# A change to a kernel

A Trainium2 kernel in Tile. Each change is traced through the code before it is run; then its result is given, and at the end why.

## The inputs

From the reference program:

~~~python
D_MODEL = 1024
BATCH = 1
SEQ = 512
DEPTH = 2
DEC_BATCH = 1
DEC_SEQ = 512
PAST_LEN = 128
PLE_DIM = 256
GRID_W = 64
N_BRANCH = 4
BRANCH_W = D_MODEL // 2
RET_HEADS = 4
RET_QK = BRANCH_W // (2 * RET_HEADS)
RET_V = BRANCH_W // RET_HEADS
RET_CHUNK = 128
ROPE_BASE = 10000.0
NAT_HEADS = 8
NAT_HD = BRANCH_W // NAT_HEADS
NAT_WIN_ROWS = 8
NAT_WIN_COLS = 16
LRU_BLOCKS = 8
LRU_BW = BRANCH_W // LRU_BLOCKS
LRU_CONV = 4
LRU_C = 8.0
HGRN_HEADS = 4
HGRN_DK = BRANCH_W // HGRN_HEADS
HGRN_DV = BRANCH_W // HGRN_HEADS
HGRN_CHUNK = 32
EPS = 1e-6
IN_SPLIT_SIZES = (
    RET_HEADS * RET_QK, RET_HEADS * RET_QK, RET_HEADS * RET_V, BRANCH_W,
    BRANCH_W, BRANCH_W, BRANCH_W, BRANCH_W,
    BRANCH_W, BRANCH_W,
    HGRN_HEADS * HGRN_DK, HGRN_HEADS * HGRN_DK, HGRN_HEADS * HGRN_DK,
    HGRN_HEADS * HGRN_DV, BRANCH_W,
)
W_IN = sum(IN_SPLIT_SIZES)
IN_SPLIT_POINTS = tuple(int(c) for c in np.cumsum(IN_SPLIT_SIZES)[:-1])
F32 = jnp.float32
~~~

The reference program's inputs, by name, type and shape:

~~~text
x_prompt: float32 [1, 512, 1024]
x_sample: float32 [1, 512, 1024]
p_prompt: float32 [2, 1, 512, 256]
p_sample: float32 [2, 1, 512, 256]
norm_mix: float32 [2, 1024]
w_in: float32 [2, 1024, 7168]
ret_decay_logit: float32 [2, 2, 4]
nat_rpb: float32 [2, 8, 15, 31]
lru_conv_w: float32 [2, 4, 512]
lru_conv_b: float32 [2, 512]
lru_wa: float32 [2, 2, 8, 64, 64]
lru_ba: float32 [2, 2, 512]
lru_wx: float32 [2, 2, 8, 64, 64]
lru_bx: float32 [2, 2, 512]
lru_lambda: float32 [2, 2, 512]
hgrn_lb_logits: float32 [2, 2, 512]
hgrn_norm: float32 [2, 512]
w_branch: float32 [2, 4, 512, 1024]
w_merge: float32 [2, 4, 1024, 1024]
w_out: float32 [2, 1024, 1024]
ple_norm: float32 [2, 1024]
w_ple_gate: float32 [2, 1024, 1024]
w_ple_proj: float32 [2, 256, 1024]
final_norm: float32 [1024]
~~~

## The kernel

This version passes the check below. Parts that the changes do not touch are left out, as marked.

~~~python
import itertools
from contextlib import ExitStack
import numpy as np
import concourse.bass as bass
import concourse.tile as tile
from concourse import bacc, mybir
from concourse.bass_utils import run_bass_kernel_spmd
F32 = mybir.dt.float32
F32R = mybir.dt.float32r
U8 = mybir.dt.uint8
AF = mybir.ActivationFunctionType
ALU = mybir.AluOpType
# ... lines 13 to 15 left out
P = 128
T = 512
DM = 1024
KD = 8
DEPTH = 2
EPS = 1e-6
END = object()
SPLIT = np.cumsum([0, 256, 256, 512, 512, 512, 512, 512, 512, 512, 512, 512, 512, 512, 512, 512])
(C_RQ, C_RK, C_RV, C_RG, C_NQ, C_NK, C_NV, C_NG, C_LX, C_LG, C_HQ, C_HFF, C_HFB, C_HI, C_HG) = [
    int(c) for c in SPLIT[:-1]]
# ... lines 26 to 30 left out
        for base in (C_HQ, C_HFF, C_HFB, C_HG):
# ... lines 32 to 34 left out
    for base, n in ((C_RQ, 2), (C_RK, 2), (C_RG, 4)):
# ... lines 36 to 62 left out
VOFF = {}
# ... lines 64 to 75 left out
class Trunk:
    def __init__(self, ctx, tc, io, order, dbg=None):
        self.tc = tc
        self.nc = tc.nc
        self.io = io
        self.order = order
        self.dbg = dbg or {}
        self.sb = ctx.enter_context(tc.tile_pool(name="sb", bufs=1))
# ... lines 84 to 92 stand in the diff
        return self.sb.tile([P, 4, T], dt, tag="b8", name=name, bufs=5)
    def m2(self, name):
        return self.sb.tile([P, T], F32, tag="m2", name=name, bufs=8)
    def tiny(self, name, w=4):
        return self.sb.tile([P, w], F32, tag=f"tiny{w}", name=name, bufs=6)
    def mm(self, name):
        return self.ps.tile([P, T], F32, tag="mm", name=name, bufs=4)
    def co(self, name):
        return self.ps.tile([P, T], F32, tag="co", name=name, bufs=4)
    @staticmethod
    def view(t, off, dims):
        ap = t[:] if not isinstance(t, bass.AP) else t
        return bass.AP(ap.tensor, ap.offset + off, [list(ap.ap[0])] + [list(d) for d in dims])
    def setup(self):
        nc, sb, io = self.nc, self.sb, self.io
# ... lines 108 to 112 left out
        self.ident = const("ident", [P, P], io["ident"])
# ... lines 114 to 116 left out
        self.lvl = sb.tile([P, 5, P], U8, tag="lvl", name="lvl")
# ... lines 118 to 122 left out
        V = nc.vector
        vec = self.vec
        def keep(name, w):
            return sb.tile([P, w], F32, tag=name, name=name)
# ... lines 127 to 129 left out
        V.tensor_scalar(out=ax, in0=x, scalar1=-1.0, scalar2=None, op0=ALU.mult)
        V.tensor_tensor(out=ax, in0=ax, in1=x, op=ALU.max)
# ... lines 132 to 136 left out
        V.tensor_scalar(out=q, in0=u, scalar1=2.0 / 17.0, scalar2=None, op0=ALU.mult)
        for n in range(7, 0, -1):
            V.scalar_tensor_tensor(out=q, in0=q, scalar=2.0 / (2 * n + 1), in1=u, op0=ALU.add, op1=ALU.mult)
        V.scalar_tensor_tensor(out=q, in0=q, scalar=2.0, in1=s, op0=ALU.add, op1=ALU.mult)
        V.tensor_scalar(out=sp, in0=x, scalar1=-1.0, scalar2=0.0, op0=ALU.mult, op1=ALU.max)
        V.tensor_add(sp, sp, q)
        self.cA = keep("cA", 16)
        V.tensor_scalar(out=self.cA, in0=sp[:, 0:16], scalar1=-4.0, scalar2=None, op0=ALU.mult)
        self.lgam = keep("lgam", 16)
        V.tensor_scalar(out=self.lgam, in0=sp[:, 16:32], scalar1=-1.0, scalar2=None, op0=ALU.mult)
        lo = VOFF["lb"]
        a0, a1 = vec[:, lo:lo + 8], vec[:, lo + 8:lo + 16]
        mx, e0, e1, rs, lb = keep("lb_m", 8), keep("lb_e0", 8), keep("lb_e1", 8), keep("lb_r", 8), keep("lb_v", 16)
        V.tensor_tensor(out=mx, in0=a0, in1=a1, op=ALU.max)
# ... lines 151 to 162 left out
        V.tensor_scalar(out=self.fa, in0=lb, scalar1=-0.5, scalar2=0.5, op0=ALU.mult, op1=ALU.add)
        V.tensor_scalar(out=self.fb, in0=lb, scalar1=0.5, scalar2=0.5, op0=ALU.mult, op1=ALU.add)
        V.tensor_scalar(out=self.ka, in0=self.fa, scalar1=0.5, scalar2=None, op0=ALU.mult)
        V.tensor_scalar(out=self.nka, in0=self.fa, scalar1=-0.5, scalar2=None, op0=ALU.mult)
# ... lines 167 to 173 left out
        self.R = [sb.tile([P, 4], F32, tag=f"R{g}", name=f"R{g}") for g in range(2)]
        self.bd = sb.tile([P, 16, 64], F32, tag="bd", name="bd")
    def vcol(self, name, l, i):
        o = (VOFF[name] if l is None else VOFF[(name, l)]) + i
        return self.vec[:, o:o + 1]
    def split(self, src, hi, lo, scale=1.0):
        nc = self.nc
        nc.scalar.activation(hi, src, AF.Copy, scale=scale)
# ... lines 182 to 186 left out
    def weights(self, l, unit):
        nc, sb = self.nc, self.sb
        i = UIDX[unit]
        raw = sb.tile([P, DM], F32, tag="wr", name=f"wr{i}", bufs=3)
        nc.sync.dma_start(out=raw, in_=self.io["wu"][l, i])
        hi = sb.tile([P, DM], F32R, tag="wh", name=f"wh{i}", bufs=2)
        lo = sb.tile([P, DM], F32R, tag="wl", name=f"wl{i}", bufs=2)
        self.split(raw, hi[:], lo[:])
        return hi, lo
    def mm3(self, out, wh, wl, xh, xl, start, stop):
        t = self.nc.tensor
# ... lines 198 to 210 stand in the diff
        for q in range(4):
            wh, wl = self.weights(l, ("v", base, q))
            for kk in range(2):
                k = 2 * q + kk
                w = slice(512 * kk, 512 * kk + 512)
# ... lines 216 to 223 stand in the diff
        out["V"] = V
        yield
    def rcol(self, sq, n, r):
        nc = self.nc
        c1 = self.co("ss")
        for c in range(4):
            nc.tensor.matmul(c1[:, c:c + 1], lhsT=sq[:, 128 * c:128 * c + 128], rhs=self.ones, start=True, stop=True)
        ms = self.tiny("ms")
        nc.vector.tensor_scalar(out=ms, in0=c1[:, 0:4], scalar1=1.0 / n, scalar2=EPS, op0=ALU.mult, op1=ALU.add)
        nc.gpsimd.tensor_tensor(out=r, in0=ms, in1=self.mhalf, op=ALU.pow)
    def rrow(self, r):
        c2 = self.co("rr")
        for c in range(4):
            self.nc.tensor.matmul(c2[:, 128 * c:128 * c + 128], lhsT=r[:, c:c + 1].to_broadcast([P, P]),
                                  rhs=self.ident, start=True, stop=True)
        return c2
    def rinv(self, sq, n):
        r = self.tiny("rt")
        self.rcol(sq, n, r)
        return self.rrow(r)
    def sumsq(self, acc, x, first, eng=None):
        nc = self.nc
        if first:
            nc.scalar.activation(acc, x, AF.Square)
        else:
# ... lines 249 to 262 stand in the diff
        t = self.s2("ot")
        if gain is None:
# ... lines 265 to 273 stand in the diff
        return b
    def x_src(self, g, l, m):
        return self.io["xT"][g, m] if l == 0 else self.x1[g][m]
    def norm_input(self, g, eng=None):
        acc = self.s2("acc")
        for m in range(8):
            x = self.s2("xin")
            self.nc.sync.dma_start(out=x, in_=self.io["xT"][g, m])
            self.sumsq(acc, x, m == 0, eng)
            yield
        self.rcol(acc, DM, self.R[g])
        yield
    def make_h(self, g, l):
        nc = self.nc
        r = self.rrow(self.R[g])
        for k in range(KD):
            x = self.s2("xh")
            nc.sync.dma_start(out=x, in_=self.x_src(g, l, k))
            nc.vector.scalar_tensor_tensor(out=x, in0=x, scalar=self.vcol("mix", l, k), in1=r, op0=ALU.mult,
                                           op1=ALU.mult)
            self.split(x, self.hh[:, k], self.hl[:, k])
# ... lines 295 to 306 stand in the diff
            nc.vector.tensor_scalar(out=f[:, i], in0=th, scalar1=self.fa[:, c:c + 1], scalar2=self.fb[:, c:c + 1],
                                    op0=ALU.mult, op1=ALU.add)
            nc.vector.tensor_scalar(out=K[:, 1 - i], in0=th, scalar1=self.nka[:, c:c + 1],
                                    scalar2=self.ka[:, c:c + 1], op0=ALU.mult, op1=ALU.add)
            if i == 0:
                Q = self.k4("Q")
# ... lines 313 to 370 stand in the diff
                    d = c % 2
# ... lines 372 to 397 stand in the diff
                                            in1=view(tprev, 1, [[nblk, 2], [2, np_]]), op=ALU.mult)
# ... lines 399 to 413 stand in the diff
        cs = self.k4("cs")
        nc.sync.dma_start(out=cs[:, 0], in_=self.io["cos"])
        nc.sync.dma_start(out=cs[:, 1], in_=self.io["sin"])
# ... lines 417 to 423 stand in the diff
            sw = self.k4("sw")
            for b in range(4):
                nc.sync.dma_start(out=sw[32 * b:32 * b + 32], in_=raw[32 * (b ^ 1):32 * (b ^ 1) + 32])
            for i in range(2):
                nc.vector.tensor_mul(raw[:, i], raw[:, i], cs[:, 0])
                nc.gpsimd.tensor_mul(sw[:, i], sw[:, i], cs[:, 1])
                nc.vector.tensor_add(raw[:, i], raw[:, i], sw[:, i])
            out[nm] = raw
            yield
    def a_core(self, l, st, out):
        V, q, k = st["V"], st["q"], st["k"]
        dist = self.flat("dist", 896)
        self.nc.sync.dma_start(out=dist, in_=self.io["dist"])
        for n in range(4):
            yield from self.a_head(l, n, V, q, k, dist, out)
    def a_head(self, l, n, V, q, k, dist, out):
        nc = self.nc
        band = self.flat("band", 896)
        c0, c1 = 8 * l + n, 8 * l + 4 + n
        nc.vector.tensor_scalar(out=band, in0=dist, scalar1=self.lgam[:, c0:c0 + 1], scalar2=None, op0=ALU.mult)
        nc.vector.scalar_tensor_tensor(out=band, in0=dist, scalar=self.sp[:, 16 + c1:17 + c1], in1=band,
                                       op0=ALU.mult, op1=ALU.min)
        nc.scalar.activation(band, band, AF.Exp)
        nc.gpsimd.tensor_add(band[:, 384:512], band[:, 384:512], self.ident)
        yield
        S = self.b8("S")
        p0 = 64 * (n % 2)
        kt, qt = k[p0:p0 + 64, n // 2], q[p0:p0 + 64, n // 2]
        for c in range(4):
# ... lines 453 to 467 stand in the diff
        V = out["V"]
        vs = self.dr.tile([8, 64, T], F32, tag="vs", name="vs", bufs=2)
        nc.sync.dma_start(out=vs[:].rearrange("(c a) b f -> (a b) c f", a=2), in_=V)
        vsrc = []
        for b, ks in enumerate((0, 8, 24, 32)):
            if b % 2 == 0:
                t = self.b8("vb")
            for hf in range(2):
                nc.sync.dma_start(out=t[:, 2 * (b % 2) + hf], in_=vs[4 * hf:4 * hf + 4, ks:ks + 32, :])
            vsrc.append([t[:, 2 * (b % 2)], t[:, 2 * (b % 2) + 1]])
        out["v"] = vsrc
        for nm, base, scale in (("q", C_NQ, 0.125), ("k", C_NK, 1.0)):
            out[nm] = []
# ... lines 481 to 487 stand in the diff
                                         z[:].rearrange("p (r b i) -> p r b i", b=4, i=16), AF.Copy, scale=scale)
                else:
                    nc.scalar.activation(d, z, AF.Copy, scale=scale)
                yield
    def b_soft(self, l, h, q, k):
        nc = self.nc
        run = self.s2("run")
        nc.sync.dma_start(out=run[:, 0:489], in_=bass.AP(self.io["rpb"].tensor, (8 * l + h) * 945,
                                                         [[63, 8], [1, 16], [1, 489]]))
        bm = self.k4("bm")[:].rearrange("p a (b t) -> p (a b) t", t=256)
# ... lines 498 to 501 left out
        p0 = 64 * (h % 2)
        qh = q[h // 4][p0:p0 + 64, (h // 2) % 2]
        kh = k[h // 4][p0:p0 + 64, (h // 2) % 2].rearrange("p (r c) -> p r c", c=64)
        S = self.k4("S")
        Sv = S[:].rearrange("p a (b t) -> p (a b) t", t=256)
        for pr in range(2):
            ps = self.co("bs")
            for i in range(2):
                b = 2 * pr + i
                ks = (0, 8, 24, 32)[b]
                nc.tensor.matmul(ps[:, 256 * i:256 * i + 256], lhsT=qh[:, 128 * b:128 * b + 128],
                                 rhs=kh[:, :, ks:ks + 32], start=True, stop=True)
            nc.vector.tensor_tensor(out=S[:, pr], in0=ps, in1=bm[:, pr:pr + 2].rearrange("p a t -> p (a t)"),
                                    op=ALU.add)
        nm, sm = self.tiny("nm"), self.tiny("sm")
        nc.vector.tensor_reduce(out=nm, in_=Sv, axis=AX.X, op=ALU.max, negate=True)
        for b in range(4):
            nc.scalar.activation(Sv[:, b], Sv[:, b], AF.Exp, bias=nm[:, b:b + 1], accum_out=sm[:, b:b + 1])
        nc.vector.reciprocal(sm, sm)
# ... lines 521 to 550 stand in the diff
                                in1=gate[:].rearrange("p (r b i) -> p r b i", b=4, i=16), op=ALU.mult)
        out.append(self.out_pair(t, f"b{pair}"))
# ... lines 553 to 575 stand in the diff
                                    op1=ALU.add)
            for w, a, b in ((0, 2, 512), (1, 1, 512), (3, 0, 511)):
                nc.vector.scalar_tensor_tensor(out=x[:, a:b], in0=z[:, a + w - 2:b + w - 2], scalar=cw(w),
                                               in1=x[:, a:b], op0=ALU.mult, op1=ALU.add)
            yield
        out["X"] = X
    def c_tile(self, l, t, X, out):
        nc = self.nc
        xc = X[:, t]
        u, a, ix = self.k4("cu"), self.k4("ca"), self.k4("ci")
        for d in range(2):
            c = 4 * d + t
            pq = []
            for gt in range(2):
                ps = self.co("cg")
                for b in range(2):
                    r = slice(64 * b, 64 * b + 64)
                    nc.tensor.matmul(ps[r], lhsT=self.bd[r, 8 * d + 4 * gt + t], rhs=xc[r], start=True, stop=True,
                                     tile_position=(64 * b, 64 * b))
                pq.append(ps)
            tr, ti = self.s2("tr"), self.s2("ti")
# ... lines 597 to 601 left out
            nc.scalar.activation(u[:, d], a[:, d], AF.Square)
            nc.vector.scalar_tensor_tensor(out=u[:, d], in0=u[:, d], scalar=1.0, in1=tr, op0=ALU.add, op1=ALU.mult)
            nc.vector.scalar_tensor_tensor(out=ix[:, d], in0=ti, scalar=1.0, in1=xc, op0=ALU.add, op1=ALU.mult)
# ... lines 605 to 611 stand in the diff
        nc.vector.tensor_tensor_scan(out=hb[:, ::-1], data0=a[:, 1, ::-1], data1=ix[:, 1, ::-1], initial=0.0,
                                     op0=ALU.mult, op1=ALU.add)
        nc.gpsimd.tensor_add(hf, hf, hb)
        nc.vector.tensor_mul(hf, hf, gate)
        out.append(self.out_pair(hf, f"c{t}"))
        yield
    def merge(self, l, j, bo, first, last):
        nc = self.nc
        for mp in range(4):
            wh, wl = self.weights(l, ("br", j, mp))
            pj = []
            for i in range(2):
                ps = self.mm("bp")
                for k in range(4):
# ... lines 626 to 635 stand in the diff
                    self.mg[m] = self.m2("mg")
                    dst = self.mg[m]
                else:
                    dst = self.s2("mt")
                nc.vector.scalar_tensor_tensor(out=dst, in0=th, scalar=1.0, in1=pj[i], op0=ALU.add, op1=ALU.mult)
                if not first:
                    nc.gpsimd.tensor_add(self.mg[m], self.mg[m], dst)
                if last:
                    t = self.k4("mhl", F32R)
                    self.split(self.mg[m], t[:, 0], t[:, 1], 0.5)
                    self.mhl[m] = t
                yield
    def w_out(self, g, l, out):
        nc = self.nc
        xh, xl = [t[:, 0] for t in self.mhl], [t[:, 1] for t in self.mhl]
# ... lines 651 to 657 stand in the diff
            nc.vector.tensor_add(x, z, xo)
            out["x"].append(x)
            if m % 4 == 0:
                hi, lo = self.b8("h2h", F32R), self.b8("h2l", F32R)
            hi_, lo_ = hi[:, m % 4], lo[:, m % 4]
            gain = self.vcol("ple", l, m)
            nc.scalar.activation(hi_, x, AF.Copy, scale=gain)
            nc.vector.scalar_tensor_tensor(out=lo_, in0=x, scalar=gain, in1=hi_.bitcast(F32), op0=ALU.mult,
                                           op1=ALU.subtract)
            out["h"].append((hi_, lo_))
            self.sumsq(acc, x, m == 0)
            yield
    def ple(self, g, l, st):
        nc = self.nc
        xs = st["x"]
        pl = []
        for k in range(2):
            pt = self.s2("pin")
# ... lines 676 to 680 left out
        for i in range(2):
            wh, wl = self.weights(l, ("pp", i))
            for m in range(4):
                ps = self.mm("pp")
                for k in range(2):
                    c = slice(256 * m + 128 * k, 256 * m + 128 * k + 128)
                    self.mm3(ps, wh[:, c], wl[:, c], pl[k][:, 0], pl[k][:, 1], k == 0, k == 1)
                if m % 2 == 0:
                    t = self.k4("ppo")
# ... lines 690 to 700 stand in the diff
            nc.vector.scalar_tensor_tensor(out=th, in0=th, scalar=1.0, in1=pp[m], op0=ALU.add, op1=ALU.mult)
            nc.vector.scalar_tensor_tensor(out=xs[m], in0=th, scalar=0.5, in1=xs[m], op0=ALU.mult, op1=ALU.add)
            self.sumsq(acc, xs[m], m == 0)
            if l < DEPTH - 1:
# ... lines 705 to 717 stand in the diff
    def show(self, name, bo):
        if name in self.dbg:
            for n in range(4):
# ... lines 721 to 788 stand in the diff
    if u[0] == "v":
        return w["w_in"][l][256 * u[2]:256 * u[2] + 256, u[1]:u[1] + 512].reshape(2, 128, 512).transpose(1, 0, 2)
# ... lines 791 to 794 left out
    src = {"mg": lambda: w["w_merge"][l, u[1]], "wo": lambda: w["w_out"][l], "pg": lambda: w["w_ple_gate"][l]}[u[0]]()
    return src[:, 128 * u[-1]:128 * u[-1] + 128].reshape(8, 128, 128).transpose(1, 0, 2)
def _arrays(w):
# ... lines 798 to 838 left out
    for b, ks in ((0, 0), (1, 8), (3, 32)):
        ws = np.clip(16 * b + i - 8, 0, 48)
        cm.append(np.where((ks + j >= ws) & (ks + j < ws + 16), 0.0, -1e30))
    a["cmask"] = np.stack(cm, axis=1).astype(f)
    return {k: np.ascontiguousarray(v) for k, v in a.items()}
def build(nc, arrays, order=((0, 0), (1, 0), (0, 1), (1, 1)), dbg=()):
    io = {k: nc.dram_tensor(k, v.shape, mybir.dt.from_np(v.dtype), kind="ExternalInput").ap()
          for k, v in arrays.items()}
    io["yT"] = nc.dram_tensor("yT", (2, 8, P, T), F32, kind="ExternalOutput").ap()
# ... lines 848 to 854 stand in the diff
    nc = bacc.Bacc("TRN2", target_bir_lowering=False, num_devices=1)
    build(nc, arrays)
    r = run_bass_kernel_spmd(nc, [arrays], core_ids=[0])
    y = r.results[0]["yT"].reshape(2, DM, T)
    return (np.ascontiguousarray(y[0].T)[None], np.ascontiguousarray(y[1].T)[None])
~~~

## The check

Each version is built for the chip and then run in the instruction-level simulator with its race detector on. The run must end, and the outputs must be finite and agree with the reference within bounds. A version can fail by a data race, a semaphore race, a deadlock, NaN or inf, wrong values, a read of memory that it has not written, or a refusal by the build. The simulator fills memory that was never written with NaN and refuses most reads of bytes that still belong to an earlier tile. Tile gives a tile its slot at its first write; tiles of one tag take their slots in the order in which the code first writes them, while other ready work may be reordered; a deadlock over slots is found when the kernel is built. The race detector takes semaphore waits and drains, with what follows from them, as order. Queue order serves between TensorE's matmuls and transposes, except in the row-tile case below; on another engine it does not order a compute instruction's write after an earlier compute instruction's read, whatever the distance. It also counts as data races, when nothing orders them, two engines on one PSUM bank and 32-partition quadrant, reads included; two matmuls from different row tiles of one tiling mode into one bank and quadrant; and two Pool instructions in which different Q7 cores both read or both write the same 16 partitions, the cores being counted from each operand's start partition. A wait on an engine's compute instruction covers its earlier compute instructions. Most reads of SBUF or PSUM bytes last written under another tensor's name are refused, padding included.

## Change 1, to the kernel above

~~~diff
--- before.py
+++ after.py
@@ -84,9 +84,9 @@
         self.ps = ctx.enter_context(tc.tile_pool(name="ps", bufs=1, space=PSUM))
         self.dr = ctx.enter_context(tc.tile_pool(name="dr", bufs=1, space=DRAM))
     def s2(self, name):
-        return self.sb.tile([P, T], F32, tag="s2", name=name, bufs=9)
+        return self.sb.tile([P, T], F32, tag="s2", name=name, bufs=11)
     def k4(self, name, dt=F32):
-        return self.sb.tile([P, 2, T], dt, tag="k4", name=name, bufs=16)
+        return self.sb.tile([P, 2, T], dt, tag="k4", name=name, bufs=15)
     def flat(self, name, w):
         return self.k4(name)[:].rearrange("p a t -> p (a t)")[:, 0:w]
     def b8(self, name, dt=F32):
@@ -198,13 +198,15 @@
         t.matmul(out, lhsT=wh, rhs=xh, start=start, stop=False)
         t.matmul(out, lhsT=wh, rhs=xl, start=False, stop=False)
         t.matmul(out, lhsT=wl, rhs=xh, start=False, stop=stop)
-    def ztile(self, l, unit, xh=None, xl=None):
+    def ztile(self, l, unit, xh=None, xl=None, bank=None):
         wh, wl = self.weights(l, unit)
-        ps = self.mm("z")
+        ps = (bank or self.mm)("z")
         for k in range(KD):
             h, lo = (self.hh[:, k], self.hl[:, k]) if xh is None else (xh[k], xl[k])
             c = slice(128 * k, 128 * k + 128)
             self.mm3(ps, wh[:, c], wl[:, c], h, lo, k == 0, k == KD - 1)
+            if k == KD // 2 - 1:
+                yield
         return ps
     def vproj(self, l, base, out):
         ps = [self.mm(f"v{c}") for c in range(4)]
@@ -216,8 +218,8 @@
                 for c in range(4):
                     t = slice(128 * c, 128 * c + 128)
                     self.mm3(ps[c], self.hh[:, k, t], self.hl[:, k, t], wh[:, w], wl[:, w], k == 0, k == KD - 1)
-            if q < 3:
-                yield
+                if k < KD - 1:
+                    yield
         V = self.b8("V")
         for c in range(4):
             self.nc.scalar.activation(V[:, c], ps[c], AF.Copy)
@@ -249,14 +251,21 @@
             s = self.s2("sq")
             nc.scalar.activation(s, x, AF.Square)
             (eng or nc.gpsimd).tensor_tensor(out=acc, in0=acc, in1=s, op=ALU.add)
-    def silu2(self, ps, name):
-        nc = self.nc
+    def whole(self, gen):
+        try:
+            while True:
+                next(gen)
+        except StopIteration as e:
+            return e.value
+    def silu2(self, l, unit, name):
+        nc = self.nc
+        ps = self.whole(self.ztile(l, unit, bank=self.co))
         th = self.s2("th")
         nc.scalar.activation(th, ps, AF.Tanh, scale=0.5)
         g = self.s2(name)
         nc.vector.scalar_tensor_tensor(out=g, in0=th, scalar=1.0, in1=ps, op0=ALU.add, op1=ALU.mult)
         return g
-    def finish_head(self, o, gate, gain, name):
+    def finish_head(self, o, gate, gain, name, out):
         nc = self.nc
         sq = self.s2("osq")
         nc.scalar.activation(sq, o, AF.Square)
@@ -265,9 +274,13 @@
             nc.vector.tensor_mul(t, o, gate)
         else:
             nc.vector.scalar_tensor_tensor(out=t, in0=o, scalar=gain, in1=gate, op0=ALU.mult, op1=ALU.mult)
-        r = self.rinv(sq, 128)
-        nc.vector.tensor_mul(t, t, r)
-        return self.out_pair(t, name)
+        yield
+        r = self.tiny("rt")
+        self.rcol(sq, 128, r)
+        yield
+        nc.vector.tensor_mul(t, t, self.rrow(r))
+        out.append(self.out_pair(t, name))
+        yield
     def out_pair(self, t, name):
         b = self.k4("bo" + name, F32R)
         self.split(t, b[:, 0], b[:, 1], 0.5)
@@ -295,12 +308,12 @@
             yield
     def d_proj(self, l, n, out):
         nc = self.nc
-        q = self.silu2(self.ztile(l, ("z", C_HQ + 128 * n)), "q2")
+        q = self.silu2(l, ("z", C_HQ + 128 * n), "q2")
         yield
         f = self.k4("f")
         K = self.k4("K")
         for i, base in ((1, C_HFF), (0, C_HFB)):
-            z = self.ztile(l, ("z", base + 128 * n))
+            z = yield from self.ztile(l, ("z", base + 128 * n))
             th = self.s2("th")
             nc.scalar.activation(th, z, AF.Tanh, scale=0.5)
             c = 8 * l + 4 * (1 - i) + n
@@ -313,58 +326,49 @@
                 nc.vector.tensor_tensor(out=Q, in0=f, in1=q[:].unsqueeze(1).to_broadcast([P, 2, T]), op=ALU.mult)
                 ks = self.s2("ks")
                 nc.gpsimd.tensor_add(ks, K[:, 0], K[:, 1])
-                by = self.co("by")
-                self.d_low(by, 0, lambda o: ks[:, o:o + 32], lambda o: q[:, o:o + 32])
-            yield
-        out.append((Q, f, K, by))
+                kc = self.d_hat(K, 1)
+            yield
+        out.append((Q, f, K, q, ks, kc))
+    def hat(self, t, m, b0, size):
+        return self.view(t, b0, [[2 * m, size // (2 * m)], [T + m, 2], [1, m]])
+    def d_hat(self, K, m):
+        kc = self.s2("kc")
+        self.nc.scalar.activation(self.view(kc, 0, [[2 * m, T // (2 * m)], [m, 2], [1, m]]), self.hat(K, m, 0, T),
+                                  AF.Copy)
+        return kc
     def d_low(self, bank, col, kf, qf):
         for b in range(16):
             r0 = 32 * (b % 4)
             self.nc.tensor.matmul(bank[r0:r0 + 32, col + 32 * (b // 4):col + 32 * (b // 4) + 32], lhsT=kf(32 * b),
                                   rhs=qf(32 * b), start=True, stop=True, tile_position=(0, r0))
     def d_core(self, l, n, st, V, out):
-        Q, f, K, by = st
+        Q, f, K, q, ks, kc = st[n]
         nc = self.nc
         view = self.view
         tp = self.k4("tp")
         AT = self.b8("AT")
-        bx = self.co("bx")
+        ac = self.sb.tile([P, P], F32, tag="ac", name="ac", bufs=2)
         tprev, nblk, toff = view(f, 0, [[1, 2 * T]]), T, 0
-        def hat(t, m, b0, size):
-            return view(t, b0, [[2 * m, size // (2 * m)], [T + m, 2], [1, m]])
+        bank = self.co("by")
+        self.d_low(bank, 0, lambda o: ks[:, o:o + 32], lambda o: q[:, o:o + 32])
         m = 1
         while m <= 256:
-            if m <= 64:
-                kc = self.s2("kc")
-                nc.scalar.activation(view(kc, 0, [[2 * m, T // (2 * m)], [m, 2], [1, m]]), hat(K, m, 0, T), AF.Copy)
-            kh = lambda size: (lambda o: kc[:, o:o + size])
-            qh = lambda size: (lambda o: hat(Q, m, o, size))
+            if m == 8:
+                bank = self.co("bx")
             if m <= 16:
-                bank, col = {1: (by, 128), 2: (by, 256), 4: (by, 384), 8: (bx, 0), 16: (bx, 128)}[m]
-                self.d_low(bank, col, kh(32), qh(32))
+                self.d_low(bank, {1: 128, 2: 256, 4: 384, 8: 0, 16: 128}[m], lambda o: kc[:, o:o + 32],
+                           lambda o: self.hat(Q, m, o, 32))
             elif m == 32:
                 for b in range(8):
                     r0 = 64 * (b % 2)
                     c0 = 256 + 64 * (b // 2)
-                    nc.tensor.matmul(bx[r0:r0 + 64, c0:c0 + 64], lhsT=kh(64)(64 * b), rhs=qh(64)(64 * b), start=True,
-                                     stop=True, tile_position=(0, r0))
+                    nc.tensor.matmul(bank[r0:r0 + 64, c0:c0 + 64], lhsT=kc[:, 64 * b:64 * b + 64],
+                                     rhs=self.hat(Q, m, 64 * b, 64), start=True, stop=True, tile_position=(0, r0))
             elif m == 64:
                 c64 = self.co("c64")
                 for c in range(4):
-                    nc.tensor.matmul(c64[:, 128 * c:128 * c + 128], lhsT=kh(128)(128 * c), rhs=qh(128)(128 * c),
-                                     start=True, stop=True)
-                nc.scalar.activation(view(AT, 0, [[T + 128, 4], [1, 128]]), c64, AF.Copy)
-                nc.scalar.activation(view(AT[0:64], 0, [[T + 128, 4], [1, 64]]),
-                                     bx[0:64, 256:512].rearrange("p (c t) -> p c t", t=64), AF.Copy)
-                nc.scalar.activation(view(AT[64:128], 64, [[T + 128, 4], [1, 64]]),
-                                     bx[64:128, 256:512].rearrange("p (c t) -> p c t", t=64), AF.Copy)
-                ac = self.s2("ac")[:, 0:P]
-                nc.scalar.activation(ac, by[:, 0:128], AF.Copy)
-                for i, (bank, col) in enumerate(((by, 128), (by, 256), (by, 384), (bx, 0), (bx, 128))):
-                    nc.vector.copy_predicated(ac, self.lvl[:, i], bank[:, col:col + 128])
-                for r in range(4):
-                    nc.scalar.activation(view(AT[32 * r:32 * r + 32], 32 * r, [[T + 128, 4], [1, 32]]),
-                                         ac[32 * r:32 * r + 32].rearrange("p (c t) -> p c t", t=32), AF.Copy)
+                    nc.tensor.matmul(c64[:, 128 * c:128 * c + 128], lhsT=kc[:, 128 * c:128 * c + 128],
+                                     rhs=self.hat(Q, m, 128 * c, 128), start=True, stop=True)
             elif m == 128:
                 c128 = self.co("c128")
                 for c in range(4):
@@ -372,26 +376,25 @@
                     o = c ^ 1
                     nc.tensor.matmul(c128[:, 128 * c:128 * c + 128], lhsT=K[:, d, 128 * c:128 * c + 128],
                                      rhs=Q[:, 1 - d, 128 * o:128 * o + 128], start=True, stop=True)
-                nc.scalar.activation(view(AT, 128, [[2 * T + 256, 2], [T - 128, 2], [1, 128]]),
-                                     c128[:].rearrange("p (a b t) -> p a b t", b=2, t=128), AF.Copy)
             else:
+                c256 = [self.co("c256") for _ in range(2)]
                 for half in range(2):
-                    cb = self.co("c256")
                     for i in range(2):
                         c = 2 * half + i
-                        nc.tensor.matmul(cb[:, 256 * i:256 * i + 256], lhsT=K[:, half, 128 * c:128 * c + 128],
+                        nc.tensor.matmul(c256[half][:, 256 * i:256 * i + 256],
+                                         lhsT=K[:, half, 128 * c:128 * c + 128],
                                          rhs=Q[:, 1 - half, 256 * (1 - half):256 * (1 - half) + 256], start=True,
                                          stop=True)
-                    nc.scalar.activation(AT[:, 2 * half:2 * half + 2, 256 * (1 - half):256 * (1 - half) + 256],
-                                         cb[:].rearrange("p (a t) -> p a t", t=256), AF.Copy)
             if m < 256:
                 np_ = nblk // 2
                 full = [[T + m, 2], [2 * m, np_], [1, m]]
                 qv, kv = view(Q, 0, full), view(K, 0, full)
                 tq = view(tprev, 1, [[nblk - 1, 2], [2, np_], [0, m]])
                 tk = view(tprev, nblk + 1, [[-(nblk + 1), 2], [2, np_], [0, m]])
+                nc.gpsimd.tensor_tensor(out=kv, in0=kv, in1=tk, op=ALU.mult)
                 nc.vector.tensor_tensor(out=qv, in0=qv, in1=tq, op=ALU.mult)
-                nc.gpsimd.tensor_tensor(out=kv, in0=kv, in1=tk, op=ALU.mult)
+                if m < 64:
+                    kc = self.d_hat(K, 2 * m)
                 if m < 128:
                     tn = view(tp, toff, [[np_, 2], [1, np_]])
                     nc.vector.tensor_tensor(out=tn, in0=view(tprev, 0, [[nblk, 2], [2, np_]]),
@@ -399,15 +402,41 @@
                     tprev = view(tp, toff, [[1, 2 * np_]])
                     toff += 2 * np_
                     nblk = np_
+            if m == 4:
+                nc.scalar.activation(ac, bank[:, 0:128], AF.Copy)
+                for i in range(3):
+                    nc.vector.copy_predicated(ac, self.lvl[:, i], bank[:, 128 * i + 128:128 * i + 256])
+            elif m == 32:
+                for i in range(2):
+                    nc.vector.copy_predicated(ac, self.lvl[:, 3 + i], bank[:, 128 * i:128 * i + 128])
+                for r in range(2):
+                    p = slice(64 * r, 64 * r + 64)
+                    nc.scalar.activation(view(AT[p], 64 * r, [[T + 128, 4], [1, 64]]),
+                                         bank[p, 256:512].rearrange("p (c t) -> p c t", t=64), AF.Copy)
+                for r in range(4):
+                    p = slice(32 * r, 32 * r + 32)
+                    nc.scalar.activation(view(AT[p], 32 * r, [[T + 128, 4], [1, 32]]),
+                                         ac[p].rearrange("p (c t) -> p c t", t=32), AF.Copy)
+            elif m == 64:
+                for r in range(2):
+                    p = slice(64 * r, 64 * r + 64)
+                    nc.scalar.activation(view(AT[p], 64 - 64 * r, [[T + 128, 4], [1, 64]]),
+                                         view(c64[p], 64 - 64 * r, [[128, 4], [1, 64]]), AF.Copy)
+            elif m == 128:
+                nc.scalar.activation(view(AT, 128, [[2 * T + 256, 2], [T - 128, 2], [1, 128]]),
+                                     c128[:].rearrange("p (a b t) -> p a b t", b=2, t=128), AF.Copy)
+            elif m == 256:
+                for half in range(2):
+                    nc.scalar.activation(AT[:, 2 * half:2 * half + 2, 256 * (1 - half):256 * (1 - half) + 256],
+                                         c256[half][:].rearrange("p (a t) -> p a t", t=256), AF.Copy)
             m *= 2
             yield
-        gate = self.silu2(self.ztile(l, ("z", C_HG + 128 * n)), "G")
+        gate = self.silu2(l, ("z", C_HG + 128 * n), "G")
         yield
         o = self.co("do")
         for c in range(4):
             nc.tensor.matmul(o, lhsT=V[:, c, 128 * n:128 * n + 128], rhs=AT[:, c], start=c == 0, stop=c == 3)
-        out.append(self.finish_head(o, gate, self.vcol("gain", l, n), f"d{n}"))
-        yield
+        yield from self.finish_head(o, gate, self.vcol("gain", l, n), f"d{n}", out)
     def a_proj(self, l, out):
         nc = self.nc
         yield from self.vproj(l, C_RV, out)
@@ -417,7 +446,7 @@
         for nm, base, scale in (("q", C_RQ, 1.0), ("k", C_RK, 0.125)):
             raw = self.k4("raw")
             for i in range(2):
-                z = self.ztile(l, ("z", base + 128 * i))
+                z = yield from self.ztile(l, ("z", base + 128 * i))
                 nc.scalar.activation(raw[:, i], z, AF.Copy, scale=scale)
                 if i == 0:
                     yield
@@ -453,15 +482,12 @@
             ps = self.co("as")
             nc.tensor.matmul(ps, lhsT=kt[:, 128 * c:128 * c + 128], rhs=qt, start=True, stop=True)
             nc.vector.tensor_mul(S[:, c], ps, band[:, 384 - 128 * c:896 - 128 * c])
-            if c % 2:
-                yield
-        gate = self.silu2(self.ztile(l, ("z", C_RG + 128 * n)), "G")
+        gate = self.silu2(l, ("z", C_RG + 128 * n), "G")
         yield
         o = self.co("ao")
         for c in range(4):
             nc.tensor.matmul(o, lhsT=V[:, c, 128 * n:128 * n + 128], rhs=S[:, c], start=c == 0, stop=c == 3)
-        out.append(self.finish_head(o, gate, None, f"a{n}"))
-        yield
+        yield from self.finish_head(o, gate, None, f"a{n}", out)
     def b_proj(self, l, out):
         nc = self.nc
         yield from self.vproj(l, C_NV, out)
@@ -481,7 +507,7 @@
             for i in range(4):
                 if i % 2 == 0:
                     out[nm].append(self.k4("nqk"))
-                z = self.ztile(l, ("z", base + 128 * i))
+                z = yield from self.ztile(l, ("z", base + 128 * i))
                 d = out[nm][i // 2][:, i % 2]
                 if nm == "q":
                     nc.scalar.activation(d.rearrange("p (b r i) -> p r b i", b=4, i=16),
@@ -521,30 +547,34 @@
         for b in range(4):
             nc.vector.tensor_scalar(out=Sv[:, b], in0=Sv[:, b], scalar1=sm[:, b:b + 1], scalar2=None, op0=ALU.mult)
         return Sv
+    def b_turn(self, S, pr):
+        pt = self.co("bt")
+        for i in range(4):
+            self.nc.tensor.transpose(pt[:, 128 * i:128 * i + 128],
+                                     S[:, 2 * pr + i // 2, 128 * (i % 2):128 * (i % 2) + 128], self.ident)
+        t = self.s2("pt")
+        self.nc.scalar.activation(t, pt, AF.Copy)
+        return t
+    def b_val(self, o, pair, pr, pts, vsrc):
+        for i in range(2):
+            b = 2 * pr + i
+            for hf in range(2):
+                for e in range(2):
+                    h = 2 * pair + e
+                    self.nc.tensor.matmul(o[64 * e:64 * e + 64, 128 * b:128 * b + 128],
+                                          lhsT=vsrc[b][hf][:, 64 * h:64 * h + 64],
+                                          rhs=pts[e][:, 256 * i + 128 * hf:256 * i + 128 * hf + 128], start=hf == 0,
+                                          stop=hf == 1, tile_position=(0, 64 * e))
     def b_pair(self, l, pair, Ss, vsrc, out):
         nc = self.nc
+        p0 = [self.b_turn(Ss[e], 0) for e in range(2)]
+        yield
+        p1 = [self.b_turn(Ss[e], 1) for e in range(2)]
         o = self.co("bo")
-        for pr in range(2):
-            pts = []
-            for e in range(2):
-                pt = self.co("bt")
-                for i in range(4):
-                    nc.tensor.transpose(pt[:, 128 * i:128 * i + 128],
-                                        Ss[e][:, 2 * pr + i // 2, 128 * (i % 2):128 * (i % 2) + 128], self.ident)
-                ptS = self.s2("pt")
-                nc.scalar.activation(ptS, pt, AF.Copy)
-                pts.append(ptS)
-            for i in range(2):
-                b = 2 * pr + i
-                for hf in range(2):
-                    for e in range(2):
-                        h = 2 * pair + e
-                        nc.tensor.matmul(o[64 * e:64 * e + 64, 128 * b:128 * b + 128],
-                                         lhsT=vsrc[b][hf][:, 64 * h:64 * h + 64],
-                                         rhs=pts[e][:, 256 * i + 128 * hf:256 * i + 128 * hf + 128], start=hf == 0,
-                                         stop=hf == 1, tile_position=(0, 64 * e))
-            yield
-        gate = self.silu2(self.ztile(l, ("z", C_NG + 128 * pair)), "G")
+        self.b_val(o, pair, 0, p0, vsrc)
+        yield
+        gate = self.silu2(l, ("z", C_NG + 128 * pair), "G")
+        self.b_val(o, pair, 1, p1, vsrc)
         t = self.s2("bt2")
         nc.vector.tensor_tensor(out=t[:].rearrange("p (r b i) -> p r b i", b=4, i=16),
                                 in0=o[:].rearrange("p (b r i) -> p r b i", b=4, i=16),
@@ -553,23 +583,25 @@
         yield
     def b_core(self, l, st, out):
         q, k, v = st["q"], st["k"], st["v"]
-        prev = None
+        done = object()
+        prev = iter(())
         for pair in range(4):
             cur = []
             for e in range(2):
                 cur.append(self.b_soft(l, 2 * pair + e, q, k))
                 yield
-            if prev is not None:
-                yield from self.b_pair(l, pair - 1, prev, v, out)
-            prev = cur
-        yield from self.b_pair(l, 3, prev, v, out)
+                if next(prev, done) is not done:
+                    yield
+            yield from prev
+            prev = self.b_pair(l, pair, cur, v, out)
+        yield from prev
     def c_proj(self, l, out):
         nc = self.nc
         for b in range(2):
             nc.sync.dma_start(out=self.bd[64 * b:64 * b + 64], in_=self.io["lru"][l, b])
         X = self.b8("X")
         for t in range(4):
-            z = self.ztile(l, ("z", C_LX + 128 * t))
+            z = yield from self.ztile(l, ("z", C_LX + 128 * t))
             cw = lambda w: self.vcol("cw", l, 4 * t + w)
             x = X[:, t]
             nc.vector.tensor_scalar(out=x, in0=z, scalar1=cw(2), scalar2=self.vcol("cb", l, t), op0=ALU.mult,
@@ -605,7 +637,7 @@
             yield
         nc.scalar.activation(u, u, AF.Sqrt, scale=-0.25)
         nc.gpsimd.tensor_mul(ix, ix, u)
-        gate = self.silu2(self.ztile(l, ("z", C_LG + 128 * t)), "G")
+        gate = self.silu2(l, ("z", C_LG + 128 * t), "G")
         yield
         hf, hb = self.s2("hfw"), self.s2("hbw")
         nc.vector.tensor_tensor_scan(out=hf, data0=a[:, 0], data1=ix[:, 0], initial=0.0, op0=ALU.mult, op1=ALU.add)
@@ -626,10 +658,10 @@
                     c = slice(512 * i + 128 * k, 512 * i + 128 * k + 128)
                     self.mm3(ps, wh[:, c], wl[:, c], bo[k][:, 0], bo[k][:, 1], k == 0, k == 3)
                 pj.append(ps)
-            yield
+                yield
             for i in range(2):
                 m = 2 * mp + i
-                g = self.ztile(l, ("mg", j, m))
+                g = yield from self.ztile(l, ("mg", j, m))
                 th = self.s2("th")
                 nc.scalar.activation(th, g, AF.Tanh, scale=0.5)
                 if first:
@@ -651,7 +683,7 @@
         acc = out["acc"] = self.s2("acc")
         out["x"], out["h"] = [], []
         for m in range(8):
-            z = self.ztile(l, ("wo", m), xh, xl)
+            z = yield from self.ztile(l, ("wo", m), xh, xl)
             xo = self.s2("xo")
             nc.sync.dma_start(out=xo, in_=self.x_src(g, l, m))
             x = self.m2("x")
@@ -690,11 +722,15 @@
                     pp += [t[:, 0], t[:, 1]]
                 nc.scalar.activation(pp[4 * i + m], ps, AF.Copy)
             yield
-        r = self.s2("R2")
-        nc.scalar.activation(r, self.rinv(st["acc"], DM), AF.Copy)
+        rt = self.tiny("rt")
+        self.rcol(st["acc"], DM, rt)
         acc = self.s2("acc")
+        r = None
         for m in range(8):
-            z = self.ztile(l, ("pg", m), [h for h, _ in st["h"]], [lo for _, lo in st["h"]])
+            z = yield from self.ztile(l, ("pg", m), [h for h, _ in st["h"]], [lo for _, lo in st["h"]])
+            if r is None:
+                r = self.s2("R2")
+                nc.scalar.activation(r, self.rrow(rt), AF.Copy)
             th = self.s2("th")
             nc.vector.tensor_mul(th, z, r)
             nc.scalar.activation(th, th, AF.Tanh, scale=0.5)
@@ -705,13 +741,16 @@
                 self.x1[g][m] = self.dr.tile([P, T], F32, tag=f"x{g}_{m}", name=f"x{g}_{m}")
                 nc.sync.dma_start(out=self.x1[g][m], in_=xs[m])
             yield
+        st["acc2"] = acc
+    def close(self, g, l, st):
+        nc = self.nc
         if l < DEPTH - 1:
-            self.rcol(acc, DM, self.R[g])
+            self.rcol(st["acc2"], DM, self.R[g])
         else:
-            r = self.rinv(acc, DM)
+            r = self.rinv(st["acc2"], DM)
             for m in range(8):
                 y = self.s2("y")
-                nc.vector.scalar_tensor_tensor(out=y, in0=xs[m], scalar=self.vcol("fin", None, m), in1=r,
+                nc.vector.scalar_tensor_tensor(out=y, in0=st["x"][m], scalar=self.vcol("fin", None, m), in1=r,
                                                op0=ALU.mult, op1=ALU.mult)
                 nc.sync.dma_start(out=self.io["yT"][g, m], in_=y)
         yield
@@ -721,68 +760,65 @@
                 for i in range(2):
                     self.nc.sync.dma_start(out=self.dbg[name][n, i], in_=bo[n][:, i].bitcast(F32))
     @staticmethod
-    def mix(dense, side, rate):
-        credit = 0.0
+    def mix(dense, *sides):
+        credit = [0.0] * len(sides)
         for _ in dense:
-            credit += rate
-            while side is not None and credit >= 1.0:
-                credit -= 1.0
-                if next(side, END) is END:
-                    side = None
+            for i, (gen, rate) in enumerate(sides):
+                credit[i] += rate
+                while credit[i] >= 1.0:
+                    credit[i] -= 1.0
+                    next(gen, None)
     @staticmethod
     def drain(*gens):
         for g in gens:
             for _ in g:
                 pass
-    def layer(self, g, l, nxt, first):
+    def layer(self, g, l, nxt, prev):
         chain = itertools.chain
         sa, sb_, sc, sd = {}, {}, {}, {}
         a, b, c, d, dst = [], [], [], [], []
         self.mg, self.mhl = [None] * 8, [None] * 8
-        self.drain(self.b_proj(l, sb_))
+        self.mix(self.b_proj(l, sb_), (prev, 0.5))
+        self.drain(prev)
         bcore = self.b_core(l, sb_, b)
-        self.mix(self.a_proj(l, sa), bcore, 1.0)
-        self.mix(chain(self.c_proj(l, sc), self.vproj(l, C_HI, sd)), bcore, 1.4)
+        self.mix(self.a_proj(l, sa), (bcore, 1.0))
+        self.mix(chain(self.c_proj(l, sc), self.vproj(l, C_HI, sd)), (bcore, 1.4))
         self.drain(bcore)
         self.show("B", b)
         acore = self.a_core(l, sa, a)
-        self.mix(self.d_proj(l, 0, dst), acore, 1.0)
-        core = chain(acore, self.d_core(l, 0, dst[0], sd["V"], d))
-        self.mix(self.merge(l, 1, b, True, False), core, 2.2)
+        self.mix(self.d_proj(l, 0, dst), (acore, 1.0))
+        ccore = chain(*[self.c_tile(l, t, sc["X"], c) for t in range(4)])
+        self.mix(self.merge(l, 1, b, True, False), (acore, 1.0), (ccore, 0.3))
+        dcore = [self.d_core(l, n, dst, sd["V"], d) for n in range(4)]
+        self.mix(self.d_proj(l, 1, dst), (acore, 1.0), (ccore, 0.5), (dcore[0], 0.5))
         self.drain(acore)
         self.show("A", a)
-        ccore = chain(*[self.c_tile(l, t, sc["X"], c) for t in range(4)])
-        self.mix(self.d_proj(l, 1, dst), core, 1.0)
-        core = chain(core, ccore)
-        self.mix(self.merge(l, 0, a, False, False), core, 1.5)
-        core = chain(self.d_core(l, 1, dst[1], sd["V"], d), core)
-        self.mix(self.d_proj(l, 2, dst), core, 3.0)
-        self.drain(core)
+        self.mix(self.merge(l, 0, a, False, False), (dcore[0], 1.0), (dcore[1], 0.7), (ccore, 0.5))
+        self.drain(dcore[0])
+        self.mix(self.d_proj(l, 2, dst), (dcore[1], 1.0), (ccore, 1.0))
+        self.mix(self.d_proj(l, 3, dst), (dcore[1], 1.0), (dcore[2], 1.0), (ccore, 1.0))
+        self.drain(ccore, dcore[1])
         self.show("C", c)
-        core = self.d_core(l, 2, dst[2], sd["V"], d)
-        self.mix(self.d_proj(l, 3, dst), core, 2.0)
-        core = chain(core, self.d_core(l, 3, dst[3], sd["V"], d))
-        self.mix(self.merge(l, 2, c, False, False), core, 2.0)
-        self.drain(core)
+        self.mix(self.merge(l, 2, c, False, False), (dcore[2], 1.0), (dcore[3], 0.8))
+        self.drain(dcore[2], dcore[3])
         self.show("D", d)
         self.drain(self.merge(l, 3, d, False, True))
         st = {}
-        side = iter(())
-        if nxt is not None:
-            side = self.make_h(*nxt)
-        self.mix(self.w_out(g, l, st), side, 1.0)
+        side = iter(()) if nxt is None else self.make_h(*nxt)
+        self.mix(self.w_out(g, l, st), (side, 0.5))
         self.drain(side)
         self.drain(self.ple(g, l, st))
+        return self.close(g, l, st)
     def run(self):
         self.x1 = {0: [None] * 8, 1: [None] * 8}
         self.setup()
         gs = sorted({g for g, l in self.order})
         self.drain(self.norm_input(gs[0], self.nc.vector))
         self.drain(self.make_h(*self.order[0]))
-        for g in gs[1:]:
-            self.drain(self.norm_input(g))
+        prev = itertools.chain(*[self.norm_input(g) for g in gs[1:]])
         for i, (g, l) in enumerate(self.order):
-            self.layer(g, l, self.order[i + 1] if i + 1 < len(self.order) else None, i == 0)
+            prev = self.layer(g, l, self.order[i + 1] if i + 1 < len(self.order) else None, prev)
+        self.drain(prev)
 def _pack_unit(w, l, u):
     if u[0] == "z":
         return w["w_in"][l][:, u[1]:u[1] + 128].reshape(8, 128, 128).transpose(1, 0, 2)
@@ -848,7 +884,8 @@
     d = {k: nc.dram_tensor("dbg" + k, (4, 2, P, T), F32, kind="ExternalOutput").ap() for k in dbg}
     with tile.TileContext(nc) as tc:
         with ExitStack() as ctx:
-            Trunk(ctx, tc, io, list(order), d).run()
+            with tc.manual_schedule(engines={mybir.EngineType.PE}):
+                Trunk(ctx, tc, io, list(order), d).run()
 def kernel(**inputs):
     w = {k: np.asarray(v) for k, v in inputs.items()}
     arrays = _arrays(w)
~~~

### Trace

1. The diff, hunk by hunk.
 - Tags: `s2` goes from 9 to 11 slots of 2 KiB, `k4` from 16 to 15 slots of 4 KiB.
 - `ztile`: becomes a generator with one yield after k = 3; optional `bank` puts it in tag `co`.
 - `vproj`: yields after each k < 7.
 - `silu2`: runs its own ztile through `whole`, in a `co` bank. `finish_head` becomes three segments.
 - `d_proj`/`d_core`: `by` moves into the core, `kc` comes from `d_hat`, new tag `ac` (2 slots of 512 B), evacuations come later in each step.
 - `a_head`: one yield fewer. `b_pair`/`b_core`: split into turns and values.
 - `c_proj`, `merge`, `w_out`, `ple`: `yield from` the ztile; `close` is split off.
 - `mix`: takes several sides. `layer`: new interleaving, with `acore` and `ccore` both beside `merge(l, 1, b, ...)`.
 - `build`: `manual_schedule` for PE, so TensorE keeps code order.

2. SBUF space. The change is +4096 for `s2`, -4096 for `k4` and +1024 for `ac`, so +1 KiB net. The constants are partly left out, so a total cannot be formed.

3. Do the `mm` banks suffice when a ztile is held across a yield? `vproj` holds four, and its sides now take gates from `co`. `merge` holds two `bp` and one `z`, so three. Closed by `ps = self.whole(self.ztile(l, unit, bank=self.co))`.

4. Do the `co` banks suffice? A `d_core` holds one bank across yields (`by` until the m == 4 evacuation, then `bx` until m == 32). Two cores hold two, and a `c_tile` step adds two `cg`: four of four. The `c256` pair is used within one step, giving three with another core. `make_h` holds `rr`, beside `w_out`, which uses `mm`. Closed.

5. Weights: `wh` and `wl` have two slots each. A dense ztile halted at k = 3 holds one pair, and a side's `whole` uses and finishes the other within its step. Two sides at one yield run one after the other. Closed by `while True: next(gen)`.

6. `b8`, five slots. `vb` twice, V of a, X and V of d make five while `bcore` runs. Later V of a, X, V of d, S and AT make five in `d_proj(l, 1)`. It fits exactly.

7. `k4` during `bcore` beside `a_proj`. `a_proj` yields 8 times in `vproj`, then 4 per q and k: 16. `bcore` takes 2, 5, 5, 5 and 3 steps. At its step 15 the live tiles are four `nqk`, two earlier S, two new S, one `bm`, two `bo`, `cs` and two `raw`: 14. With `sw` in place of `bm` it is 14 again. Fifteen slots hold this.

8. `k4` in `d_proj(l, 0)` beside `acore`. `d_proj` yields once after `silu2` and twice per base: 5. `a_head` now has five segments: band; S with the gate; `ao` with t; `rcol`; `out_pair`. So head 0 ends exactly here. Live afterwards: four `bo` of b, two `raw` (q and k), `dist`, one `bo` of a, and f, K, Q of head d0. That is 4 + 2 + 1 + 1 + 3 = 11.

9. `self.mix(self.merge(l, 1, b, True, False), (acore, 1.0), (ccore, 0.3))`. Each mp gives six yields: two after the `bp` tiles, then two for each of two gates.
 - Yields 1 to 3: head 1 segments 1 to 3; its band comes (12 live) and goes after S (11).
 - Yield 4: head 1 `rcol`. `ccore` credit reaches 1.2, so `c_tile` 0 runs d = 0 and first writes `u, a, ix = self.k4("cu"), self.k4("ca"), self.k4("ci")`. Live: 14.
 - Yield 5: head 1 `out_pair`, a second `bo` of a. Live: 15 of 15.
 - Yield 6, the end of mp 0: head 2 segment 1, `band = self.flat("band", 896)`, first written by the `tensor_scalar` from `dist`. This is the sixteenth.

10. Is any of the fifteen free without passing this point in code order?
 - The four `bo` of b are read by `bo[k][:, 0], bo[k][:, 1]` in mp 1 to 3.
 - Both `raw` are read by heads 2 and 3 (`k[p0:p0 + 64, n // 2]`), and `dist` by their bands.
 - Both `bo` of a are read in `merge(l, 0, a, ...)`.
 - f, K and Q are read by `d_core` 0, which starts in `d_proj(l, 1)`.
 - `u`, `a` and `ix` are needed by d = 1 (yield 7), the square root (yield 10) and the scans (yield 14).
 None is dead.

11. Could `ccore` run ahead and free `u` or `a` while band 2 waits? At yield 7 the sides go in order, `acore` first. Head 2 issues four `as` matmuls, filling four `co` banks. Each is released only by `nc.vector.tensor_mul(S[:, c], ps, band[...])`, which needs band 2. The head's gate ztile then wants a fifth `co` bank. TensorE is in manual order, so everything behind that gate waits, the `cg` matmuls of d = 1 and the rest of `merge` included. These are the instructions that would free `u`, `a`, `ix` or the `bo` tiles. The other engines may reorder, but the needed results all come from TensorE. The cycle is band 2, then S, then `co`, then the gate, then `cg` or `merge`, then a `k4` slot, then band 2.

12. Is the count fragile by one? Head 2's `out_pair` at yield 10 would make 16 even without a band. At yield 11 band 3 would make 17, since the `c_tile` trio lives until yield 14. The sixteen slots of the earlier version would not cover this either. The earlier order did not run `ccore` beside `acore`.

13. Remaining places. `copy_predicated` on `ac` keeps the level order, with `lvl` 0 to 2 from `by` columns 128, 256, 384 and 3 to 4 from `bx` columns 0, 128. The m == 64 evacuation writes only off-diagonal halves, which `AT` needs once m == 32 has filled the diagonal ones. `d_hat(K, 2 * m)` follows the K multiply and gives the same hat as before. In `b_pair` the two e matmuls share row tile 0 at different column tiles, as before. In `close`, the `m2` tiles of x are read before the next layer's `mg`, because `prev` is drained first. No wrong value appears here.

14. The finding that decides is the demand for sixteen `k4` tiles against fifteen slots in the first layer, with TensorE's fixed order shutting the way out. It follows from code order and is met at build time, before any value is computed. The forecast is a slot deadlock found by the build.

Verdict before the run: it deadlocks (chance of passing: 5 in 100).

### Result

The version deadlocked.

~~~text
DeadlockException: Deadlock detected!
Tile band_2186 (needed by I-2187, InstTensorScalarPtr from kernel.py::472) is waiting for a slot of tag 'k4' of pool 'sb' (bufs=15); all of that tag's slots are held by K_1834, Q_1971, boa0_1983, boa1_2167, bob0_981, bob1_1216, bob2_1453, bob3_1573, ca_2125, ci_2126, cu_2124, dist_1826, f_1833, raw_1031, raw_1219.
Tile wh84_2297 (needed by I-2299, InstActivation from kernel.py::181) is waiting for a slot of tag 'wh' of pool 'sb' (bufs=2); all of that tag's slots are held by wh30_2225, wh83_2193.
Tile wr31_2438 (needed by I-2439, InstDMACopy from kernel.py::191) is waiting for a slot of tag 'wr' of pool 'sb' (bufs=3); all of that tag's slots are held by wr76_2374, wr84_2295, wr85_2348.
Tile z_2229 (needed by I-2230, InstMatmult from kernel.py::198) is waiting for a slot of tag 'co' of pool 'ps' (bufs=4); all of that tag's slots are held by as_2211, as_2214, as_2217, as_2220.
If the tiles on a line above must be live at the same time, raise bufs= for their tag or give some of them another tag.
  line 893, in kernel: build(nc, arrays)
  line 885, in build: with tile.TileContext(nc) as tc:
~~~

## Trying a fix

Steps 9 to 11 found it. `band_2186` is head 2's band; its fifteen holders are bob0 to bob3, boa0, boa1, dist, two raw, f, K, Q and the trio `cu_2124`, `ca_2125`, `ci_2126`. The four `as` tiles holding `co` are the closed way out. The trio must start after `acore`.

~~~diff
--- before.py
+++ after.py
@@ -789,5 +789,5 @@
         self.mix(self.d_proj(l, 0, dst), (acore, 1.0))
         ccore = chain(*[self.c_tile(l, t, sc["X"], c) for t in range(4)])
-        self.mix(self.merge(l, 1, b, True, False), (acore, 1.0), (ccore, 0.3))
+        self.mix(self.merge(l, 1, b, True, False), (acore, 1.0))
         dcore = [self.d_core(l, n, dst, sd["V"], d) for n in range(4)]
         self.mix(self.d_proj(l, 1, dst), (acore, 1.0), (ccore, 0.5), (dcore[0], 0.5))
~~~

Heads 1 to 3 end by yield 15 of `merge(l, 1, ...)`; its `k4` peak becomes 14, at band 3. `ccore` then starts in `d_proj(l, 1)`: the next peak is 14, when `d_core` 1 takes `tp` in `merge(l, 0, ...)`. `ccore` finishes its sixteen segments in `d_proj(l, 2)`. `co` needs at most four, `b8` at most four there, and `s2` stays below eleven. The SBUF total, with left-out constants, and faults behind the deadlock remain the risk. Chance of passing: 77 in 100.

The patched version passed the check.

The run confirms that the patch cures the slot deadlock; it was not run on a chip. The forecast's `s2` and `co` counts were not measured, but the SBUF total fits. "The trio must start after `acore`" is too strong: from yield 12, after head 3's S, ten `k4` tiles are live, so the trio would fit. Given up is `ccore` beside `acore` in `merge(l, 1, ...)`; its later overlaps stay.

## Why change 1 failed

The message gives the rule: a tile whose tag has no free slot waits, and a circle of such waits stops the build. Before the change `ccore` was made only after `merge(l, 1, ...)` and chained behind the other cores, so its trio never met a band, and `k4` had one slot more. The patch lowers demand, so the check is not merely silenced.

On a chip. The build stops while the instructions are being ordered, so no program exists and nothing reaches a chip.

The trace in hindsight. The forecast was right. Steps 9 to 11 decided it.
Step 6 is false: "V of a, X, V of d, S and AT make five in `d_proj(l, 1)`". `acore` has 20 segments, 5 run in `d_proj(l, 0)` and 15 in the merge, and `AT` is first written at m == 32, so two (X, V of d) are live. Its "vb twice, V of a, X and V of d make five while `bcore` runs" is false too: `bcore` has 20 steps, 16 run beside `a_proj` and the last four by the third yield of `c_proj`, long before V of d is written, so the peak there is four.
Step 7 is false in its counts: `q[h // 4]` and `k[h // 4]` read the first `nqk` of q and of k for the last time at head 3, `bcore` step 5. So two `nqk`, not four, are live at step 15, and the total is 12. With `sw` for k the count is 10 by code order, since step 15 reads the other two for the last time. Its conclusion, that fifteen slots hold this, stands.
Step 1 is false in "`a_head`: one yield fewer": with `finish_head` counted, a head has five yields before and after the change.
Step 12 is false in its reason, "the `c_tile` trio lives until yield 14": `cu` is last read in the third `c_tile` segment. Step 10 puts that segment at yield 10, but `credit` summed in floating point is just below 1 there, so it runs at yield 11, after band 3 in code order. Band 3 does make 17 by code order, but the last reads of `cu`, on ScalarE and Pool, do not need band 3 and may go first, leaving 16. So "The sixteen slots of the earlier version would not cover this either" is not shown for this merge; it was not run.
Step 2 left its total open on left-out lines. The patched version keeps the same slots and passed, so the space suffices.
Step 13 found no wrong value in the rest of the change, and the patched version, which keeps that code, agrees with the reference.

To carry over. When a change makes more generators overlap or cuts a shared tag's slots, list the live tiles of that tag at each yield. Where they exceed the slots, check whether the dependencies and any fixed engine order, here TensorE's, let one of them be freed first.
